# A change to a kernel

A Trainium2 kernel in Tile for eight cores. Each change is traced through the code before it is run; then its result is given, and at the end why.

## The inputs

From the reference program:

~~~python
D_MODEL = 1024
BATCH = 1
SEQ = 256
DEPTH = 2
D_FF = 2816
D_MIX = D_MODEL
POOL_CH = D_MIX // 2
POOL_WINDOWS = (2, 4, 8, 16)
POOL_GROUPS = len(POOL_WINDOWS)
POOL_GC = POOL_CH // POOL_GROUPS
CONV_CH = D_MIX - POOL_CH
CONV_WIDTH = 31
AB_IN = POOL_CH + 2 * CONV_CH
SGU_CH = D_MIX
SGU_HEADS = 8
SGU_HC = SGU_CH // SGU_HEADS
CHUNK = 128
N_EVEN = (DEPTH + 1) // 2
N_ODD = DEPTH // 2
EPS = 1e-6
kernel_name = "hybrid_pool_conv_sgu_macaron"
_drawn_inputs = setup_float32
def setup_float32(seed: int = 0) -> dict:
    key = jax.random.key(0)
    ks = iter(jax.random.split(key, 32))
    def nrm(shape, scale):
        return jax.random.normal(next(ks), shape, jnp.float32) * scale
    def gain(shape):
        return 1.0 + nrm(shape, 0.05)
    return {
        "x": nrm((BATCH, SEQ, D_MODEL), 1.0),
        "ffn1_norm": gain((DEPTH, D_MODEL)),
        "ffn1_w_in": nrm((DEPTH, D_MODEL, 2 * D_FF), D_MODEL ** -0.5),
        "ffn1_w_out": nrm((DEPTH, D_FF, D_MODEL), D_FF ** -0.5),
        "mix_norm": gain((DEPTH, D_MODEL)),
        "ffn2_norm": gain((DEPTH, D_MODEL)),
        "ffn2_w_in": nrm((DEPTH, D_MODEL, 2 * D_FF), D_MODEL ** -0.5),
        "ffn2_w_out": nrm((DEPTH, D_FF, D_MODEL), D_FF ** -0.5),
        "ab_w_in": nrm((N_EVEN, D_MODEL, AB_IN), D_MODEL ** -0.5),
        "pool_w": nrm((N_EVEN, POOL_GROUPS, POOL_GC, POOL_GC), POOL_GC ** -0.5),
        "pool_b": nrm((N_EVEN, POOL_GROUPS, POOL_GC), 0.02),
        "pool_scale": 0.5 + nrm((N_EVEN, POOL_CH), 0.05),
        "conv_w": nrm((N_EVEN, CONV_WIDTH, CONV_CH), CONV_WIDTH ** -0.5),
        "conv_b": nrm((N_EVEN, CONV_CH), 0.02),
        "conv_ln_g": gain((N_EVEN, CONV_CH)),
        "conv_ln_b": nrm((N_EVEN, CONV_CH), 0.02),
        "ab_w_out": nrm((N_EVEN, D_MIX, D_MODEL), D_MIX ** -0.5),
        "sgu_w_in": nrm((N_ODD, D_MODEL, 2 * SGU_CH), D_MODEL ** -0.5),
        "sgu_ln_g": gain((N_ODD, SGU_CH)),
        "sgu_ln_b": nrm((N_ODD, SGU_CH), 0.02),
        "sgu_w": nrm((N_ODD, SGU_HEADS, CHUNK, CHUNK), CHUNK ** -0.5),
        "sgu_b": 1.0 + nrm((N_ODD, SGU_HEADS, CHUNK), 0.05),
        "sgu_w_out": nrm((N_ODD, SGU_CH, D_MODEL), SGU_CH ** -0.5),
        "final_norm": gain((D_MODEL,)),
    }
def setup_float32(seed=0):
    import zlib
    import numpy as np
    out = dict(_drawn_inputs(seed))
    spreads = {}
    factors = {'pool_b': 7.805,
     'conv_b': 3.172,
     'conv_ln_b': 6.462,
     'sgu_ln_g': 3.727,
     'sgu_ln_b': 8.0,
     'sgu_b': 3.485}
    for name, (base, spread) in spreads.items():
        noise = np.random.default_rng([zlib.crc32(name.encode()), seed]).standard_normal(out[name].shape)
        drawn = base * np.exp(spread * noise) if base else spread * noise
        out[name] = __import__('jax').numpy.asarray(drawn.astype(out[name].dtype))
    for name, factor in factors.items():
        out[name] = (out[name] * factor).astype(out[name].dtype)
    return out
def setup_inputs():
    return {k: jnp.asarray(v).astype(jnp.bfloat16) for k, v in setup_float32(0).items()}
~~~

## The kernel

This version passes the check below. Parts that the changes do not touch are left out, as marked.

~~~python
import ml_dtypes
import numpy as np
import concourse.bass as bass
from concourse import mybir
EIGHT = ("core_a", "core_b", "hbm")
BF = mybir.dt.bfloat16
F32 = mybir.dt.float32
AF = mybir.ActivationFunctionType
OP = mybir.AluOpType
D, FF, FS = 1024, 2816, 352
MT = [128, 128, 96]
EPS = 1e-6
WINDOWS = (2, 4, 8, 16)
def input_shard_spec():
    return {
# ... lines 16 to 19 left out
        "sgu_ln_g": (None, EIGHT),
        "sgu_ln_b": (None, EIGHT),
        "sgu_b": (None, EIGHT, None),
        "conv_w": (None, None, EIGHT),
        "conv_b": (None, EIGHT),
        "conv_ln_g": (None, EIGHT),
        "conv_ln_b": (None, EIGHT),
        "pool_w": (None, ("core_a", "core_b"), "hbm", None),
        "pool_b": (None, ("core_a", "core_b"), None),
        "pool_scale": (None, ("core_a", "core_b")),
    }
def band_matrices():
    t = np.arange(128)
    out = np.zeros((4, 128, 3, 128), np.float32)
    for g, w in enumerate(WINDOWS):
        for tt in range(128):
            lo = max(0, tt - w + 1)
            out[g, lo : tt + 1, 0, tt] = 1.0 / min(tt + 1, w)
            out[g, lo : tt + 1, 1, tt] = 1.0 / w
            for s in range(tt - w + 1, 0):
                out[g, 128 + s, 2, tt] = 1.0 / w
        out[g, t, 0, t] -= 1.0
        out[g, t, 1, t] -= 1.0
    return out.reshape(4 * 128, 384)
def kernel(tc, ins, outs):
    nc = tc.nc
    E = mybir.EngineType
    out = outs[0]
    groups = [list(range(8))]
    npbf = ml_dtypes.bfloat16
    sel_np = np.tile(np.eye(16, dtype=np.float32), (8, 1))
    st2_np = np.tile(np.eye(64, dtype=np.float32), (2, 1)) * 0.5
    const_d = nc.inline_tensor(
        np.concatenate([np.eye(128, dtype=np.float32), sel_np, 0.5 * sel_np, st2_np], axis=1).astype(npbf),
        name="k_consts")
    band_d = nc.inline_tensor(band_matrices().astype(npbf), name="k_bands")
# ... lines 56 to 62 stand in the diff
            for l in range(6):
                for n in range(2):
                    recv_a2a[h, l, n] = P.tile([128, 512], BF, name=f"ra{h}{l}{n}")
                    recv_ag[h, l, n] = P.tile([128, 128, 4], BF, name=f"rg{h}{l}{n}")
                    shared += [recv_a2a[h, l, n][:], recv_ag[h, l, n][:]]
                recv_rt[h, l] = P.tile([128, 1], F32, name=f"rt{h}{l}")
                shared.append(recv_rt[h, l][:])
            for m in range(2):
                recv_st[h, m] = P.tile([128, 8, 6], F32, name=f"rs{h}{m}")
                shared.append(recv_st[h, m][:])
        n_cc = 2 * (6 * 5 + 2)
        xt = [P.tile([128, D], BF, name=f"xt{h}") for h in range(2)]
        xown = P.tile([32, D], BF, name="xown")
# ... lines 76 to 80 left out
        prm0 = P.tile([40, 128], BF, name="prm0")
        prm1 = P.tile([32, 128], BF, name="prm1")
        band = P.tile([128, 3, 128], BF, name="band")
        win, wout = {}, {}
        for l in (0, 2, 3, 5):
            win[l] = P.tile([128, 8, 2, FS], BF, name=f"win{l}")
            wout[l] = P.tile([128, 3, D], BF, name=f"wout{l}")
        wab = P.tile([128, 8, 192], BF, name="wab")
        wabo_p = P.tile([128, D], BF, name="wabo_p")
        wabo_c = P.tile([64, D], BF, name="wabo_c")
        poolw = P.tile([64, 128], BF, name="poolw")
        wsg = P.tile([128, 8, 2, 128], BF, name="wsg")
# ... lines 93 to 96 left out
        convb_row = P.tile([1, 64], BF, name="convb_row")
        ones_col = P.tile([128, 1], BF, name="ones_col")
        ones_row = P.tile([1, 128], BF, name="ones_row")
        warm = P.tile([128, 512], BF, name="warm")
        mhalf = P.tile([128, 1], F32, name="mhalf")
        gvA = P.tile([128, 16], F32, name="gvA")
        gvec = P.tile([128, 40], F32, name="gvec")
        gv1 = P.tile([128, 32], F32, name="gv1")
        pbh = P.tile([128, 1], F32, name="pbh")
        gbuf = P.tile([128, 288], BF, name="gbuf")
        cdiag = P.tile([128, 16, 64], BF, name="cdiag")
        wT = P.tile([128, 128], BF, name="wT")
        tsg = P.tile([128, 128], F32, name="tsg")
        junk = P.tile([128, 1], F32, name="junk")
        SP = nc.sync
        ACT = nc.scalar
        def ffn_src(l):
            i, nm = {0: (0, "ffn1"), 2: (0, "ffn2"), 3: (1, "ffn1"), 5: (1, "ffn2")}[l]
            return ins[nm + "_w_in"][i], ins[nm + "_w_out"][i]
        def dma(o, i):
            return SP.dma_start(out=o, in_=i)
        def load_win(l, k):
            src = ffn_src(l)[0][k * 128:(k + 1) * 128, :].rearrange("p (g f) -> p g f", g=2)
            return dma(win[l][:, k, :, :], src[:, :, bass.ds(pid * FS, FS)])
        def load_wout(l, j):
            m = MT[j]
            return dma(wout[l][:m, j, :], ffn_src(l)[1][j * 128:j * 128 + m, :])
        def load_wab(lo, sec):
            src = ins["ab_w_in"][0].rearrange("(k p) f -> p k f", p=128)
            return dma(wab[:, :, lo:lo + 64], src[:, :, bass.ds(pid * 64 + sec, 64)])
        def loads_for(l):
            th = []
            if l == 4:
                src = ins["sgu_w_in"][0].rearrange("(k p) (g f) -> p k g f", p=128, g=2)
                for k in range(8):
                    th.append(lambda k=k: dma(wsg[:, k, :, :], src[:, k, :, bass.ds(pid * 128, 128)]))
                th.append(lambda: dma(wsgo[:], ins["sgu_w_out"][0]))
                th.append(lambda: dma(sgw[:], ins["sgu_w"][0, 0]))
                th.append(lambda: dma(sgb_row[:], ins["sgu_b"][0]))
                th.append(lambda: dma(sgbb[:], ins["sgu_ln_b"][0, :].partition_broadcast(128)))
            else:
                for k in range(8):
                    th.append(lambda k=k: load_win(l, k))
                for j in range(3):
# ... lines 141 to 159 stand in the diff
                return gvA[:, o:o + 8]
            o = {1: 0, 2: 16, 4: 8, 5: 24, 6: 32}[l]
            return gvec[:, o:o + 8]
        with tc.manual_schedule(engines={E.PE, E.DVE, E.Activation, E.Pool, E.SP}), \
                tc.collective(replica_groups=groups, shared_outs=shared, sems=n_cc) as cc:
            sem_i = [0]
            def next_sem():
                sem_i[0] += 1
                return cc.sems[sem_i[0] - 1]
            def a2a(dst, src):
                s = next_sem()
                inc = cc.remote_dma_broadcast_einops(
                    dst[:], src[:], remote_sem=s, rearrange="R (S p) f -> S (R p) f")
                cc.wait_inc(s, inc, acquire=[dst[:]])
            def allgather(dst, src, pat):
                s = next_sem()
                inc = cc.remote_dma_broadcast_einops(dst[:], src[:], remote_sem=s, repeat=pat)
                cc.wait_inc(s, inc, acquire=[dst[:]])
            def rsqrt(src, m, tagn):
                r = W.tile([m, 1], F32, name="rs" + tagn, tag="rs" + tagn, bufs=4)
                nc.gpsimd.tensor_tensor(r[:], src, mhalf[:m, :], OP.pow)
                return r
# ... lines 182 to 189 stand in the diff
            nc.vector.memset(mhalf[:], -0.5)
            nc.vector.memset(ones_col[:], 1.0 / 1024.0)
            nc.vector.memset(ones_row[:], 1.0)
            nc.vector.memset(prm1[:], 0.0)
            nc.vector.memset(gbuf[:], 0.0)
            nc.vector.memset(junk[:], 0.0)
            ACT.activation(junk[:], mhalf[:], AF.Silu)
            for k in range(8):
                load_win(0, k)
            dma(xt[1][:], ins["x"][0, 128:256, :])
            for j in range(3):
# ... lines 201 to 224 stand in the diff
                    nc.tensor.matmul(pw[:, :cols], warm[:, 0:128], warm[:, :cols], start=True, stop=True)
            def prm_setupA():
                pt = psum("u", [128, 16], BF)
                nc.tensor.transpose(pt[:], prmA[:, :], ident[0:16, 0:16])
                nc.vector.tensor_copy(gvA[:], pt[:])
            def prm_setup0():
                pt = psum("u", [128, 40], BF)
                nc.tensor.transpose(pt[:], prm0[:, :], ident[0:40, 0:40])
                nc.vector.tensor_copy(gvec[:], pt[:])
            def prm_setup1():
                pt = psum("u", [128, 32], BF)
                nc.tensor.transpose(pt[:], prm1[:, :], ident[0:32, 0:32])
                nc.vector.tensor_copy(gv1[:], pt[:])
                nc.vector.tensor_scalar(pbh[:], gv1[:, 0:1], 0.5, None, OP.mult)
                nc.vector.tensor_tensor(
                    cdiag[:], st2.unsqueeze(1).to_broadcast([128, 16, 64]),
                    gv1[:, 16:32].unsqueeze(2).to_broadcast([128, 16, 64]), OP.mult)
            def start(h):
                ss = W.tile([128, 1], F32, name="ss")
                sq = W.tile([128, D], BF, name="sqs", bufs=1)
                ACT.activation(sq[:], xt[h][:], AF.Square, accum_out=ss[:])
                pts = []
                for n, tag in ((0, "sel"), (1, "o1")):
                    xn[h, 0, n] = P.tile([128, 128, 4], BF, name=f"xn0{h}{n}")
                    pt = psum(tag, [128, 4, 128], BF)
                    pts.append(pt)
                    for b in range(4):
                        nc.tensor.transpose(pt[:, b, :], xt[h][:, (4 * n + b) * 128:(4 * n + b + 1) * 128], ident)
                nc.vector.tensor_tensor(
                    xn[h, 0, 0][:].rearrange("p t k -> p k t"), pts[0][:],
                    G(0)[:, 0:4].unsqueeze(2).to_broadcast([128, 4, 128]), OP.mult)
                nc.vector.tensor_tensor(
                    xn[h, 0, 1][:].rearrange("p t k -> p k t"), pts[1][:],
                    G(0)[:, 4:8].unsqueeze(2).to_broadcast([128, 4, 128]), OP.mult)
                ms = W.tile([128, 1], F32, name="ms1")
                nc.vector.tensor_scalar(ms[:], ss[:], 1.0 / D, EPS, OP.mult, OP.add)
                rtok[h, 0] = rsqrt(ms[:], 128, "1")
            def start_own():
                pt = psum("sel", [128, 8, 32], BF)
# ... lines 264 to 268 left out
            def out_steps(h, l, parts):
                po = {}
                def mm(j, last):
                    lhs, rhs = parts(j)
                    for n in range(2):
                        if j == 0:
                            po[n] = psum(f"o{n}", [128, 512])
                        m_ = nc.tensor.matmul(po[n][:], lhs, rhs[:, n * 512:(n + 1) * 512],
                                              start=j == 0, stop=last)
                        if last:
                            sb = W.tile([128, 512], BF, name=f"part{h}{n}")
                            if n == 0:
                                ACT.copy(sb[:], po[n][:])
# ... lines 282 to 288 stand in the diff
                sl = sel[1.0 if l in (1, 4) else 0.5]
                def p1(n):
                    if n == 0:
                        st["xnew"] = P.tile([128, 8, 16], F32, name=f"xr{h}{l}")
                        st["sq"] = W.tile([128, 8, 16], BF, name="sq")
                    xnew = st["xnew"]
                    ks = slice(4 * n, 4 * n + 4)
                    pss = psum("sel", [128, 4, 16])
                    for b in range(4):
                        nc.tensor.matmul(pss[:, b, :], recv_a2a[h, l, n][:, b * 128:(b + 1) * 128],
                                         sl, start=True, stop=True)
                    nc.vector.tensor_tensor(xnew[:, ks, :], xres[h][:, ks, :], pss[:], OP.add)
                    xs = P.tile([128, 16, 4], BF, name=f"xsend{h}{l}{n}")
                    nc.vector.tensor_tensor(xs[:].rearrange("p t k -> p k t"), xnew[:, ks, :],
                                            G(l + 1)[:, ks].unsqueeze(2).to_broadcast([128, 4, 16]), OP.mult)
                    allgather(recv_ag[h, l, n], xs, "R p t k -> S p (R t) k")
                    xn[h, l + 1, n] = recv_ag[h, l, n]
                    if n == 1:
                        xres[h] = xnew
                        ACT.activation(st["sq"][:], xnew[:], AF.Square)
                def p2():
                    pst = psum("u", [16, 1])
                    for b in range(8):
                        nc.tensor.matmul(pst[:], st["sq"][:, b, :], ones_col[:], start=b == 0, stop=b == 7)
                    ms = W.tile([16, 1], F32, name="ms")
                    nc.vector.tensor_scalar(ms[:], pst[:], EPS, None, OP.add)
# ... lines 315 to 333 stand in the diff
                def tr(c):
                    m = MT[c]
                    pt, s = st[c]
                    hh = W.tile([128, 128], BF, name="hh", bufs=3)
                    nc.vector.scalar_tensor_tensor(hh[:, :m], pt[:, 1, :], rtok[h, l][:], s[:, :m], OP.mult, OP.mult)
                    pT = psum("u", [m, 128], BF)
                    nc.tensor.transpose(pT[:], hh[:, :m], ident)
                    if c == 1:
                        ACT.copy(ht[:m, c, :], pT[:])
                    else:
# ... lines 344 to 350 stand in the diff
                                             start=k == 0, stop=k == 7)
# ... lines 352 to 372 stand in the diff
                st = {}
# ... lines 374 to 383 stand in the diff
                    th = W.tile([128, 64], F32, name="th")
                    ACT.activation(th[:], pt[:, 64:128], AF.Tanh, scale=rh[:])
                    ar = W.tile([128, 64], F32, name="ar")
                    nc.vector.tensor_scalar(ar[:], pt[:, 0:64], r[:], None, OP.mult)
                    utok[h] = P.tile([128, 64], BF, name=f"utok{h}")
                    ACT.activation(utok[h][:], pt[:, 128:192], AF.Copy, scale=r[:])
                    gt = W.tile([128, 2, 64], BF, name="gt")
                    nc.vector.scalar_tensor_tensor(
                        gt[:], th[:].unsqueeze(1).to_broadcast([128, 2, 64]), 1.0,
                        ar[:].unsqueeze(1).to_broadcast([128, 2, 64]), OP.add, OP.mult)
                    st["gt"] = gt
                def tr():
                    pT = psum("u", [128, 128], BF)
                    nc.tensor.transpose(pT[:], st["gt"][:].rearrange("p a b -> p (a b)"), ident)
                    nc.vector.tensor_copy(gbuf[0:64, cols], pT[0:64, :])
                    ACT.copy(gbuf[64:128, colu], pT[64:128, :])
                def pool():
                    pp = psum("u", [64, 128])
                    if h == 0:
                        mm = nc.tensor.matmul(pp[:], utok[0][:], band[:, 0, :], start=True, stop=True)
# ... lines 404 to 425 stand in the diff
                    nc.tensor.matmul(pm[:], poolw[:], st["pl"][:], start=True, stop=True)
                    mp = W.tile([128, 128], BF, name="mp")
                    nc.vector.tensor_scalar(mp[:], pm[:], pbh[:], gv1[:, 1:2], OP.add, OP.mult)
                    st["mp"] = mp
                def ln():
                    mv = W.tile([128, 2], F32, name="mv")
                    nc.vector.bn_aggr(mv[:], recv_st[h, 0][:].rearrange("p r s -> p (r s)"))
                    ve = W.tile([128, 1], F32, name="ve")
                    nc.vector.tensor_scalar(ve[:], mv[:, 1:2], EPS, None, OP.add)
                    r = rsqrt(ve[:], 128, "v")
                    st["ln"] = (mv, r)
                def ln2():
                    mv, r = st["ln"]
                    yn = W.tile([128, 64], BF, name="yn")
                    nc.vector.tensor_scalar(yn[:], st["y"][:], mv[:, 0:1], r[:], OP.subtract, OP.mult)
                    pt = psum("u", [64, 128], BF)
                    nc.tensor.transpose(pt[:], yn[:], ident)
                    mc = W.tile([64, 128], BF, name="mc")
# ... lines 444 to 453 stand in the diff
                pt = psum("u", [128, 128], BF)
                nc.tensor.transpose(pt[:], msk[:], ident)
                nc.vector.tensor_copy(wT[:], pt[:])
                p2_ = psum("u", [128, 128])
                nc.tensor.matmul(p2_[:], sgbb[:], wT[:], start=True, stop=False)
                nc.tensor.matmul(p2_[:], ones_row[:], sgb_row[:], start=False, stop=True)
                nc.vector.tensor_copy(tsg[:], p2_[:])
            def sgu_front(h):
# ... lines 462 to 471 stand in the diff
                    nc.vector.bn_stats(bst[:], v[:])
                    allgather(recv_st[h, 1], bst, "R p s -> S p R s")
                    u = W.tile([128, 128], BF, name="usg")
                    ACT.activation(u[:], pt[:, 0, :], AF.Gelu, scale=rtok[h, l][:])
                    if h == 1:
                        ACT.activation(junk[:], mhalf[:], AF.Silu)
                    st["v"], st["u"] = v, u
                def tu():
                    pT = psum("u", [128, 128], BF)
                    nc.tensor.transpose(pT[:], st["u"][:], ident)
                    uT = W.tile([128, 128], BF, name="uT")
                    nc.vector.tensor_copy(uT[:], pT[:])
                    st["uT"] = uT
                def ln():
                    mv = W.tile([128, 2], F32, name="mv")
                    nc.vector.bn_aggr(mv[:], recv_st[h, 1][:].rearrange("p r s -> p (r s)"))
                    ve = W.tile([128, 1], F32, name="ve")
                    nc.vector.tensor_scalar(ve[:], mv[:, 1:2], EPS, None, OP.add)
                    st["ln"] = (mv, rsqrt(ve[:], 128, "v"))
                def mixm():
# ... lines 492 to 508 stand in the diff
                def one(n):
                    pt = psum(f"o{n}", [128, 4, 128], BF)
                    for b in range(4):
                        nc.tensor.transpose(pt[:, b, :], xk(h, 6, 4 * n + b), ident)
                    flat = pt[:].rearrange("p a b -> p (a b)")
                    cs = slice(512 * n, 512 * n + 512)
                    if n == 0:
                        nc.vector.tensor_scalar(osb[:, cs], flat, rtok[h, 6][:], None, OP.mult)
# ... lines 517 to 523 stand in the diff
                    if l == 1:
                        f = ab_front(h)
                    elif l == 4:
                        f = sgu_front(h)
                    else:
# ... lines 529 to 573 stand in the diff
~~~

## The check

Each version is built for the chip and then run in the instruction-level simulator with its race detector on. The run must end, and the outputs must be finite and agree with the reference within bounds. A version can fail by a data race, a semaphore race, a deadlock, NaN or inf, wrong values, a read of memory that it has not written, or a refusal by the build. The simulator fills memory that was never written with NaN and refuses most reads of bytes that still belong to an earlier tile. Tile gives a tile its slot at its first write; tiles of one tag take their slots in the order in which the code first writes them, while other ready work may be reordered; a deadlock over slots is found when the kernel is built. The race detector takes semaphore waits and drains, with what follows from them, as order. Queue order serves between TensorE's matmuls and transposes, except in the row-tile case below; on another engine it does not order a compute instruction's write after an earlier compute instruction's read, whatever the distance. It also counts as data races, when nothing orders them, two engines on one PSUM bank and 32-partition quadrant, reads included; two matmuls from different row tiles of one tiling mode into one bank and quadrant; and two Pool instructions in which different Q7 cores both read or both write the same 16 partitions, the cores being counted from each operand's start partition. A wait on an engine's compute instruction covers its earlier compute instructions. Most reads of SBUF or PSUM bytes last written under another tensor's name are refused, padding included.

## Change 1, to the kernel above

~~~diff
--- before.py
+++ after.py
@@ -56,7 +56,7 @@
     with tc.sbuf_pool(name="sb", bufs=1) as P, tc.sbuf_pool(name="wk", bufs=2) as W, \
             tc.psum_pool(name="ps", bufs=1) as PP:
         def psum(tag, shape, dt=F32):
-            return PP.tile(shape, dt, tag=tag, name="ps_" + tag, bufs=2 if tag in "gu" else 1)
+            return PP.tile(shape, dt, tag=tag, name="ps_" + tag, bufs=2 if tag == "u" else 1)
         recv_a2a, recv_ag, recv_st, recv_rt = {}, {}, {}, {}
         shared = []
         for h in range(2):
@@ -141,19 +141,9 @@
                     th.append(lambda j=j: load_wout(l, j))
             return th
         queue = loads_for(2) + loads_for(3) + loads_for(4) + loads_for(5)
-        def pump(after, n=1):
-            last_mm.append(after)
-            for _ in range(n):
-                if queue:
-                    d = queue.pop(0)()
-                    tc.add_manual_dep(
-                        d.ins, after.ins.name,
-                        mybir.DependencyInfo(mybir.DependencyClass.Sync, mybir.DependencyReason.DATA),
-                        reason="pace")
-        last_mm = []
-        def need(l):
-            while len(queue) > {0: 99, 1: 99, 2: 34, 3: 23, 4: 11, 5: 0}[l]:
-                pump(last_mm[-1])
+        def op(eng):
+            return lambda d, o, *deps: (eng, d, o, deps)
+        PE, DVE, AC, PO, DMA = (op(e) for e in ("PE", "DVE", "ACT", "PO", "DMA"))
         def G(l):
             if l in (0, 3):
                 o = {0: 0, 3: 8}[l]
@@ -182,8 +172,8 @@
             xn, xres, rtok = {}, {}, {}
             def xk(h, l, k):
                 return xn[h, l, k // 4][:, :, k % 4]
-            dma(xt[0][:], ins["x"][0, 0:128, :])
             pid = SP.partition_id()
+            ACT.dma_start(out=xt[0][:], in_=ins["x"][0, 0:128, :])
             ACT.dma_start(out=prmA[:], in_=ins["ffn1_norm"][:, :].rearrange("l (k p) -> (l k) p", p=128))
             ACT.dma_start(out=consts[:], in_=const_d[:, :])
             nc.vector.memset(warm[:], 0.0)
@@ -201,24 +191,31 @@
                 load_wout(0, j)
             for h in range(2):
                 dma(xown[h * 16:(h + 1) * 16, :], ins["x"][0, bass.ds(pid * 16 + h * 128, 16), :])
-            for r, nm in ((0, "mix_norm"), (16, "ffn2_norm")):
-                dma(prm0[r:r + 16, :], ins[nm][:, :].rearrange("l (k p) -> (l k) p", p=128))
-            dma(prm0[32:40, :], ins["final_norm"][:].rearrange("(k p) -> k p", p=128))
-            load_wab(0, 512)
-            load_wab(64, 1024)
-            load_wab(128, 0)
-            dma(prm1[0:1, :], ins["pool_b"][0])
-            dma(prm1[1:2, :], ins["pool_scale"][:, :])
-            dma(prm1[2:3, 0:64], ins["conv_ln_g"][:, :])
-            dma(prm1[3:4, 0:64], ins["conv_ln_b"][:, :])
-            dma(prm1[4:5, :], ins["sgu_ln_g"][:, :])
-            dma(prm1[16:31, :], ins["conv_w"][0, 0:30, :].rearrange("(j s) c -> j (s c)", s=2))
-            dma(prm1[31:32, 0:64], ins["conv_w"][0, 30:31, :])
-            dma(convb_row[:], ins["conv_b"][:, :])
-            dma(band[:], band_d[bass.ds((pid // 2) * 128, 128), :].rearrange("p (m t) -> p m t", m=3))
-            dma(poolw[:], ins["pool_w"][0, 0])
-            dma(wabo_p[:], ins["ab_w_out"][0, bass.ds((pid // 2) * 128, 128), :])
-            dma(wabo_c[:], ins["ab_w_out"][0, bass.ds(pid * 64 + 512, 64), :])
+            small = [
+                (prm0[0:16, :], ins["mix_norm"][:, :].rearrange("l (k p) -> (l k) p", p=128)),
+                (prm0[16:32, :], ins["ffn2_norm"][:, :].rearrange("l (k p) -> (l k) p", p=128)),
+                (prm0[32:40, :], ins["final_norm"][:].rearrange("(k p) -> k p", p=128)),
+                None, None, None,
+                (prm1[0:1, :], ins["pool_b"][0]),
+                (prm1[1:2, :], ins["pool_scale"][:, :]),
+                (prm1[2:3, 0:64], ins["conv_ln_g"][:, :]),
+                (prm1[3:4, 0:64], ins["conv_ln_b"][:, :]),
+                (prm1[4:5, :], ins["sgu_ln_g"][:, :]),
+                (prm1[16:31, :], ins["conv_w"][0, 0:30, :].rearrange("(j s) c -> j (s c)", s=2)),
+                (prm1[31:32, 0:64], ins["conv_w"][0, 30:31, :]),
+                (convb_row[:], ins["conv_b"][:, :]),
+                (band[:], band_d[bass.ds((pid // 2) * 128, 128), :].rearrange("p (m t) -> p m t", m=3)),
+                (poolw[:], ins["pool_w"][0, 0]),
+                (wabo_p[:], ins["ab_w_out"][0, bass.ds((pid // 2) * 128, 128), :]),
+                (wabo_c[:], ins["ab_w_out"][0, bass.ds(pid * 64 + 512, 64), :])]
+            secs = [(0, 512), (64, 1024), (128, 0)]
+            for it in small:
+                if it is None:
+                    load_wab(*secs.pop(0))
+                else:
+                    dma(*it)
+            for th in queue:
+                th()
             def dummies(n, cols=512):
                 pw = psum("dm", [128, 512])
                 for _ in range(n):
@@ -282,7 +279,6 @@
                             else:
                                 nc.vector.tensor_copy(sb[:], po[n][:])
                             a2a(recv_a2a[h, l, n], sb)
-                    pump(m_)
                 return mm
             def back(h, l):
                 st = {}
@@ -315,19 +311,23 @@
                     r = rsqrt(ms[:], 16, "16")
                     allgather(recv_rt[h, l], r, "R p o -> S (R p) o")
                     rtok[h, l + 1] = recv_rt[h, l]
-                return [("P1a", lambda: p1(0), 0.1, "Oy", 1.9), ("P1b", lambda: p1(1), 0.1, "Oy", 2.2),
-                        ("P2", p2, 0.2, "P1b", 0.65)]
+                return [("P1a", lambda: p1(0), [PE(.09, "S0", "A0"), DVE(.42, "xs0", "S0"), DMA(.36, "X0", "xs0")]),
+                        ("P1b", lambda: p1(1), [PE(.09, "S1", "A1"), DVE(.42, "xs1", "S1"), DMA(.36, "X1", "xs1"),
+                                                AC(.2, "sq", "xs1")]),
+                        ("P2", p2, [PE(.21, "pst", "sq"), DVE(.07, "ms", "pst"), PO(.51, "pw", "ms"),
+                                    DMA(.01, "R", "pw")])]
             def ffn_front(h, l):
                 ht = W.tile([128, 3, 128], BF, name=f"ht{h}")
                 st = {}
                 def proj(c, pt=None):
                     m = MT[c]
                     if pt is None:
-                        pt = psum("g", [128, 2, m])
+                        if c == 0:
+                            st["g"] = psum(f"g{h}", [128, 512])
+                        pt = st["g"][:, (c % 2) * 256:(c % 2) * 256 + 2 * m].rearrange("p (g m) -> p g m", g=2)
                         for k in range(8):
-                            mm = nc.tensor.matmul(pt[:], xk(h, l, k), win[l][:, k, :, c * 128:c * 128 + m],
+                            mm = nc.tensor.matmul(pt, xk(h, l, k), win[l][:, k, :, c * 128:c * 128 + m],
                                                   start=k == 0, stop=k == 7)
-                        pump(mm)
                     s = W.tile([128, 128], BF, name="silu", bufs=4)
                     ACT.activation(s[:, :m], pt[:, 0, :], AF.Silu, scale=rtok[h, l][:])
                     st[c] = (pt, s)
@@ -344,7 +344,7 @@
                         nc.vector.tensor_copy(ht[:m, c, :], pT[:])
                 o = out_steps(h, l, lambda j: (ht[:MT[j], j, :], wout[l][:MT[j], j, :]))
                 def first():
-                    pts = [psum(t, [128, 2, MT[c]]) for c, t in enumerate(("g", "g", "o0"))]
+                    pts = [psum(t, [128, 2, MT[c]]) for c, t in enumerate(("g0", "g1", "o0"))]
                     for k in range(8):
                         for c in range(3):
                             nc.tensor.matmul(pts[c][:], xk(h, l, k), win[l][:, k, :, c * 128:c * 128 + MT[c]],
@@ -352,21 +352,25 @@
                     for c in range(3):
                         proj(c, pts[c])
                 if (h, l) == (0, 0):
-                    c0 = [("C2", first, 3.0, None, 0)]
-                    c1 = []
-                    c2 = []
-                else:
-                    c0 = [("C0", lambda: proj(0), 1.05, "P1b", 2.0)]
-                    c1 = [("C1", lambda: proj(1), 1.05, "C0", 0)]
-                    c2 = [("C2", lambda: proj(2), 0.8, "C1", 0)]
-                t0 = "C0" if c1 else "C2"
-                t1 = "C1" if c1 else "C2"
-                return (c0 + c1 + [("T0", lambda: tr(0), 0.07, t0, 0.85)] + c2
-                        + [("T1", lambda: tr(1), 0.07, t1, 0.85),
-                           ("O0", lambda: o(0, False), 0.53, "T0", 0.4),
-                           ("T2", lambda: tr(2), 0.07, "C2", 0.75),
-                           ("O1", lambda: o(1, False), 0.53, "T1", 0.4),
-                           ("Oy", lambda: o(2, True), 0.53, "T2", 0.4)])
+                    front = [("CF", first, [PE(3.0, "c2")])]
+                    return front + [(f"T{c}", lambda c=c: tr(c), []) for c in range(3)] + [
+                        ("O0", lambda: o(0, False), []), ("O1", lambda: o(1, False), []),
+                        ("Oy", lambda: o(2, True), [AC(.48, "p0"), DVE(.6, "p1"), DMA(.36, "A0", "p0"),
+                                                    DMA(.36, "A1", "p1")])]
+                fr = []
+                for c, d in enumerate((1.05, 1.05, .79)):
+                    fr.append((f"C{c}", lambda c=c: proj(c),
+                               [PE(d / 2, "ca", "X0"), PE(d / 2, f"c{c}", "X1"), AC(.25, f"s{c}", f"c{c}", "R")]))
+                tt = []
+                for c in range(3):
+                    cp = (AC if c == 1 else DVE)(.15, f"ht{c}", f"tp{c}")
+                    tt.append((f"T{c}", lambda c=c: tr(c),
+                               [DVE(.26, f"hh{c}", f"s{c}"), PE(.07, f"tp{c}", f"hh{c}"), cp]))
+                oo = [("O0", lambda: o(0, False), [PE(.53, "o0", "ht0")]),
+                      ("O1", lambda: o(1, False), [PE(.53, "o1", "ht1")]),
+                      ("Oy", lambda: o(2, True), [PE(.53, "oy", "ht2"), AC(.48, "p0", "oy"), DVE(.6, "p1", "oy"),
+                                                  DMA(.36, "A0", "p0"), DMA(.36, "A1", "p1")])]
+                return [fr[0], fr[1], tt[0], fr[2], tt[1], oo[0], tt[2], oo[1], oo[2]]
             utok = {}
             def ab_front(h):
                 l = 1
@@ -374,10 +378,10 @@
                 cols = slice(30 + h * 128, 158 + h * 128)
                 colu = slice(29 + h * 128, 157 + h * 128)
                 def proj():
-                    pt = psum("g", [128, 192])
+                    st["g"] = psum(f"g{h}", [128, 512])
+                    pt = st["g"][:, 0:192]
                     for k in range(8):
-                        mm = nc.tensor.matmul(pt[:], xk(h, l, k), wab[:, k, :], start=k == 0, stop=k == 7)
-                    pump(mm)
+                        mm = nc.tensor.matmul(pt, xk(h, l, k), wab[:, k, :], start=k == 0, stop=k == 7)
                     r = rtok[h, l]
                     rh = W.tile([128, 1], F32, name="rh")
                     nc.vector.tensor_scalar(rh[:], r[:], 0.5, None, OP.mult)
@@ -404,22 +408,20 @@
                     else:
                         nc.tensor.matmul(pp[:], utok[1][:], band[:, 1, :], start=True, stop=False)
                         mm = nc.tensor.matmul(pp[:], utok[0][:], band[:, 2, :], start=False, stop=True)
-                    pump(mm)
                     pl = W.tile([64, 128], BF, name="pl")
                     ACT.copy(pl[:], pp[:])
                     st["pl"] = pl
                 def conv():
-                    py = psum("g", [128, 64])
-                    nc.tensor.matmul(py[:], ones_row[:], convb_row[:], start=True, stop=False)
+                    py = st["g"][:, 256:320]
+                    nc.tensor.matmul(py, ones_row[:], convb_row[:], start=True, stop=False)
                     for j in range(16):
                         o = h * 128 + 2 * j
-                        mm = nc.tensor.matmul(py[:], gbuf[:, o:o + 128], cdiag[:, j, :], start=False, stop=j == 15)
-                    pump(mm)
+                        mm = nc.tensor.matmul(py, gbuf[:, o:o + 128], cdiag[:, j, :], start=False, stop=j == 15)
                     bst = P.tile([128, 6], F32, name=f"bst{h}0")
-                    nc.vector.bn_stats(bst[:], py[:])
+                    nc.vector.bn_stats(bst[:], py)
                     allgather(recv_st[h, 0], bst, "R p s -> S p R s")
                     ysb = W.tile([128, 64], F32, name="ysb")
-                    ACT.copy(ysb[:], py[:])
+                    ACT.copy(ysb[:], py)
                     st["y"] = ysb
                 def mix():
                     pm = psum("u", [128, 128])
@@ -444,10 +446,19 @@
                     ACT.activation(mc[:], pt[:], AF.Silu, bias=gv1[0:64, 3:4], scale=gv1[0:64, 2:3])
                     st["mc"] = mc
                 o = out_steps(h, l, lambda j: (st["mc"][:], wabo_c[:]) if j else (st["mp"][:], wabo_p[:]))
-                return [("C0", proj, 0.8, "P1b", 2.0), ("T", tr, 0.07, "C0", 1.0), ("pool", pool, 0.1, "C0", 0.8),
-                        ("conv", conv, 0.57, "T", 0.45), ("mix", mix, 0.07, "pool", 0.5),
-                        ("ln", ln, 0.0, "conv", 1.7), ("O0", lambda: o(0, False), 0.53, "mix", 0.6),
-                        ("ln2", ln2, 0.07, "ln", 1.2), ("Oy", lambda: o(1, True), 0.53, "ln2", 0.6)]
+                return [("C0", proj, [PE(.4, "ca", "X0"), PE(.4, "c0", "X1"), DVE(.07, "rh", "R"),
+                                      AC(.2, "th", "c0", "rh"), DVE(.19, "ar", "c0"), AC(.2, "ut", "c0"),
+                                      DVE(.2, "gt", "th", "ar")]),
+                        ("T", tr, [PE(.07, "tp", "gt"), DVE(.13, "g0", "tp"), AC(.16, "g1", "tp")]),
+                        ("conv", conv, [PE(.6, "cv", "g0", "g1"), DVE(.13, "bs", "cv"), DMA(.07, "B", "bs"),
+                                        AC(.1, "y", "cv")]),
+                        ("pool", pool, [PE(.1, "pp", "ut"), AC(.16, "pl", "pp")]),
+                        ("mix", mix, [PE(.07, "pm", "pl"), DVE(.32, "mp", "pm")]),
+                        ("O0", lambda: o(0, False), [PE(.53, "o0", "mp")]),
+                        ("ln", ln, [DVE(.12, "mv", "B"), DVE(.07, "ve", "mv"), PO(.51, "rv", "ve")]),
+                        ("ln2", ln2, [DVE(.22, "yn", "rv"), PE(.07, "yt", "yn"), AC(.34, "mc", "yt")]),
+                        ("Oy", lambda: o(1, True), [PE(.53, "oy", "mc"), AC(.48, "p0", "oy"), DVE(.6, "p1", "oy"),
+                                                    DMA(.36, "A0", "p0"), DMA(.36, "A1", "p1")])]
             def sgu_setup():
                 msk = W.tile([128, 128], BF, name="msk")
                 nc.gpsimd.affine_select(msk[:], sgw[:], [[-1, 128]], OP.is_ge, 0.0, base=0, channel_multiplier=1)
@@ -462,10 +473,10 @@
                 l = 4
                 st = {}
                 def proj():
-                    pt = psum("g", [128, 2, 128])
+                    st["g"] = psum(f"g{h}", [128, 512])
+                    pt = st["g"][:, 0:256].rearrange("p (g m) -> p g m", g=2)
                     for k in range(8):
-                        mm = nc.tensor.matmul(pt[:], xk(h, l, k), wsg[:, k, :, :], start=k == 0, stop=k == 7)
-                    pump(mm)
+                        mm = nc.tensor.matmul(pt, xk(h, l, k), wsg[:, k, :, :], start=k == 0, stop=k == 7)
                     v = W.tile([128, 128], F32, name="v")
                     ACT.activation(v[:], pt[:, 1, :], AF.Gelu, scale=rtok[h, l][:])
                     bst = P.tile([128, 6], F32, name=f"bst{h}1")
@@ -492,17 +503,22 @@
                     mv, r = st["ln"]
                     vn = W.tile([128, 128], BF, name="vn")
                     nc.vector.tensor_scalar(vn[:], st["v"][:], mv[:, 0:1], r[:], OP.subtract, OP.mult)
-                    pm = psum("g", [128, 128])
-                    mm = nc.tensor.matmul(pm[:], vn[:], wT[:], start=True, stop=True)
-                    pump(mm)
+                    pm = st["g"][:, 256:384]
+                    mm = nc.tensor.matmul(pm, vn[:], wT[:], start=True, stop=True)
                     z = W.tile([128, 128], F32, name="z")
-                    nc.vector.scalar_tensor_tensor(z[:], pm[:], gv1[:, 4:5], tsg[:], OP.mult, OP.add)
+                    nc.vector.scalar_tensor_tensor(z[:], pm, gv1[:, 4:5], tsg[:], OP.mult, OP.add)
                     zu = W.tile([128, 128], BF, name="zu")
                     nc.vector.tensor_tensor(zu[:], z[:], st["uT"][:], OP.mult)
                     st["zu"] = zu
                 o = out_steps(h, l, lambda j: (st["zu"][:], wsgo[:]))
-                return [("C0", proj, 1.05, "P1b", 2.0), ("tu", tu, 0.07, "C0", 0.9), ("ln", ln, 0.0, "C0", 2.3),
-                        ("mixm", mixm, 0.07, "ln", 1.2), ("Oy", lambda: o(0, True), 0.53, "mixm", 0.8)]
+                return [("C0", proj, [PE(.53, "ca", "X0"), PE(.53, "c0", "X1"), AC(.25, "v", "c0", "R"),
+                                      DVE(.2, "bs", "v"), DMA(.07, "B", "bs"), AC(.25 + 1.4 * h, "u", "c0")]),
+                        ("tu", tu, [PE(.07, "ut", "u"), DVE(.13, "uT", "ut")]),
+                        ("ln", ln, [DVE(.12, "mv", "B"), DVE(.07, "ve", "mv"), PO(.51, "rv", "ve")]),
+                        ("mixm", mixm, [DVE(.26, "vn", "rv"), PE(.07, "pm", "vn"), DVE(.26, "z", "pm"),
+                                        DVE(.2, "zu", "z", "uT")]),
+                        ("Oy", lambda: o(0, True), [PE(.53, "oy", "zu"), AC(.48, "p0", "oy"), DVE(.6, "p1", "oy"),
+                                                    DMA(.36, "A0", "p0"), DMA(.36, "A1", "p1")])]
             def final(h):
                 r = {}
                 osb = P.tile([128, D], BF, name=f"osb{h}")
@@ -517,7 +533,8 @@
                     else:
                         ACT.activation(osb[:, cs], flat, AF.Copy, scale=rtok[h, 6][:])
                     dma(out[0, h * 128:(h + 1) * 128, cs], osb[:, cs])
-                return [("F0", lambda: one(0), 0.27, "P1b", 2.0), ("F1", lambda: one(1), 0.27, "P1b", 2.1)]
+                return [("F0", lambda: one(0), [PE(.27, "f0", "X0"), DVE(.4, "q0", "f0", "R")]),
+                        ("F1", lambda: one(1), [PE(.27, "f1", "X1"), AC(.57, "q1", "f1", "R")])]
             def stream(h):
                 s = []
                 for l in range(6):
@@ -529,45 +546,69 @@
                         f = ffn_front(h, l)
                     b = back(h, l)
                     if (h, l) == (0, 0):
-                        b = [("own", start_own, 0.3, None, 0)] + b + [("prm1", prm_setup1, 0.1, None, 0)]
+                        b = [("own", start_own, [PE(.3, "own")])] + b
+                    if (h, l) == (1, 0):
+                        b = [("prm1", prm_setup1, [PE(.07, "pr"), DVE(1.4, "pd", "pr")])] + b
                     if (h, l) == (1, 3):
-                        f = f[:-1] + [("sg", sgu_setup, 0.3, None, 0)] + f[-1:]
-                        f.append(("tab", lambda: ACT.activation(junk[:], mhalf[:], AF.Gelu), 0.0, None, 0))
-                    for name, fn, d, dep, lat in f + b:
-                        s.append((name, l, fn, d, dep, lat))
-                for name, fn, d, dep, lat in final(h):
-                    s.append((name, 6, fn, d, dep, lat))
+                        f = f[:-1] + [("sg", sgu_setup, [PE(.07, "g1"), DVE(.13, "g2", "g1"), PE(.2, "g3", "g2"),
+                                                         DVE(.2, "g4", "g3")])] + f[-1:]
+                        f.append(("tab", lambda: ACT.activation(junk[:], mhalf[:], AF.Gelu), [AC(1.4, "tab")]))
+                    s += [(name, l, fn, ops) for name, fn, ops in f + b]
+                s += [(name, 6, fn, ops) for name, fn, ops in final(h)]
                 return s
-            def run(streams, t0):
-                pe = 0.0
-                pos = [0, 0]
-                done = [dict(), dict()]
-                while pos[0] < len(streams[0]) or pos[1] < len(streams[1]):
+            LAT = {("PE", "DVE"): .2, ("PE", "ACT"): .2, ("ACT", "DVE"): .12, ("ACT", "PE"): .12, ("DVE", "PE"): .16,
+                   ("DVE", "ACT"): .12, ("DVE", "DVE"): .13, ("DVE", "PO"): .16, ("PO", "DVE"): .1,
+                   ("DVE", "DMA"): .5, ("ACT", "DMA"): .5, ("PO", "DMA"): .7, ("DMA", "PE"): .7, ("DMA", "DVE"): .7,
+                   ("DMA", "ACT"): .35}
+            def simulate(ops, clock, done):
+                clock, done = dict(clock), dict(done)
+                pe = None
+                for eng, d, o, deps in ops:
+                    t = clock[eng]
+                    for x in deps:
+                        if x in done:
+                            te, et = done[x]
+                            t = max(t, te + LAT.get((et, eng), 0.0))
+                    if pe is None and (eng == "PE" or not any(x[0] == "PE" for x in ops)):
+                        pe = t
+                    clock[eng] = t + d
+                    done[o] = (t + d, eng)
+                return pe if pe is not None else 0.0, clock, done
+            def run(streams):
+                clock = dict(PE=0.0, DVE=0.0, ACT=0.0, PO=0.0, DMA=0.0)
+                pos = [0] * len(streams)
+                done = [dict() for _ in streams]
+                owner = None
+                while True:
                     cand = []
-                    for h in range(2):
-                        if pos[h] == len(streams[h]):
-                            continue
-                        name, l, fn, d, dep, lat = streams[h][pos[h]]
-                        ready = t0[h]
-                        if dep is not None and dep in done[h]:
-                            ready = max(ready, done[h][dep] + lat)
-                        cand.append((max(ready, pe), ready, l, h))
-                    start_t, ready, l, h = min(cand)
-                    name, l, fn, d, dep, lat = streams[h][pos[h]]
-                    gap = start_t - pe
-                    if gap > 0.5 and 0 < l < 6:
-                        dummies(int((gap - 0.2) / 0.27))
-                    if name in ("C0", "sg"):
-                        need(l + 1 if name == "sg" else l)
+                    for h, q in enumerate(streams):
+                        if pos[h] < len(q):
+                            name, l, fn, ops = q[pos[h]]
+                            if name[0] in "OF" and owner not in (None, h):
+                                continue
+                            pe, c, dn = simulate(ops, clock, done[h])
+                            bias = .3 if name[0] == "P" else 0.0
+                            cand.append((max(pe - bias, clock["PE"]), l, h, pe, c, dn))
+                    if not cand:
+                        return
+                    _, l, h, pe, c, dn = min(cand, key=lambda x: x[:3])
+                    name, l, fn, ops = streams[h][pos[h]]
+                    gap = pe - clock["PE"]
+                    if gap > .35 and l < 6 and any(x[0] == "PE" for x in ops):
+                        dummies(int((gap - .2) / .066), 128)
                     fn()
+                    if name[0] == "O":
+                        owner = None if name == "Oy" else h
                     pos[h] += 1
-                    pe = start_t + d
-                    done[h][name] = pe
-            dummies(9)
+                    clock, done[h] = c, dn
+            dummies(6)
             prm_setupA()
             start(0)
             f0 = stream(0)
-            f0.pop(0)[2]()
+            for _ in range(4):
+                f0.pop(0)[2]()
             start(1)
+            for _ in range(3):
+                f0.pop(0)[2]()
             prm_setup0()
-            run([f0, stream(1)], [0.0, 1.0])
+            run([f0, stream(1)])
~~~

### Trace

1. Hunks in order.
 - `psum`: tag "g" with two buffers goes; only "u" keeps two.
 - `pump`/`need` are replaced by `op`, a descriptor maker.
 - The load of `xt[0]` moves from SP to the ACT queue, after `pid`.
 - The small loads become a list with three `None` slots for `load_wab`; then the whole `queue` is issued.
 - `pump` leaves `out_steps`; `back` returns op lists.
 - `ffn_front` uses one bank `g{h}` in halves, and `first` uses g0, g1, o0.
 - `ab_front` puts the projection at columns 0:192 and the conv at 256:320; `sgu_front` uses 0:256 and 256:384.
 - `final` gets op lists.
 - `stream` moves "prm1" from stream 0 to stream 1; `run` becomes a simulated list scheduler.
 - The start-up pops four steps, runs `start(1)`, then pops three.

2. PSUM count: u 2, g0, g1, o0, o1, sel, dm one each gives 8 banks of 2 KiB. `[128, 512]` F32 is exactly 2 KiB. It fits.

3. Does sharing a bank spoil accumulation? In `proj`, C0 writes 0:256, C1 writes 256:512, C2 writes 0:192. Each loop of 8 ends before the next `start=True`, so the cleared bits belong to finished groups; the Trainium skill's PSUM page says bits are cleared, not data. C2 overwrites C0's half, but the list `fr[0], fr[1], tt[0], fr[2]` puts T0's DVE read before it. Two engines on this bank lie within one tensor, a pair that Tile orders. No fault shows here.

4. Does `first` hold o0 too long? T2 reads it, and the new list has T0, T1, T2 before O0. `start(1)` takes "sel" and "o1" after T2, and DVE reads both there before O0 writes o1. Closed by the order of pops: 4, `start(1)`, 3.

5. Loads: `pid` is formed before `load_win(0, k)`. `small` has three `None`s and `secs` three entries. `prm1` is memset before its DMAs. The loaders in `queue` that use `l` capture it as the argument of `loads_for`. All weights have their own tiles, so issuing early overwrites nothing.

6. The moved setup. `prm_setup1` is the printed writer of `gv1`, `pbh` and `cdiag`. The readers in stream 0 at l = 1 are `conv` (`cdiag[:, j, :]`), `mix` (`pbh`, `gv1[:, 1:2]`) and `ln2`. Formerly "prm1" closed `b` of (0, 0), so it always preceded stream 0's layer 1. Now it stands in `if (h, l) == (1, 0)`, after stream 1's seven FFN steps C0, C1, T0, C2, T1, O0, T2, O1, Oy (nine, in fact). Nothing ties stream 0's conv to it: the op "conv" depends on `"g0", "g1"` only. Does the scheduler nevertheless reach prm1 first? It has to be run by hand.

7. `run([f0, stream(1)])`, with f0 beginning at own; all clocks 0, done empty, key `max(pe - bias, clock["PE"]), l, h`.
 - own (h0) wins on h: PE .30.
 - P1a (h0), tie on h: PE .39; xs0 from .59 to 1.01; X0 from 1.51 to 1.87.
 - P1b (h0): PE .48; xs1 from 1.01 to 1.43; X1 from 1.93 to 2.29; sq from 1.55 to 1.75.
 - P2 would start at 1.87, key 1.57; stream 1's C0 has key .48 and wins: PE 1.53; ACT s0 from 1.75 to 2.00.
 - C1 (h1), key 1.53 against 1.57: PE 2.58; s1 from 2.78 to 3.03.
 - P2 key 2.58; T0 (h1) has hh0 from 2.12 to 2.38, then PE at 2.58. The tie goes to h0. P2: PE 2.79; ms from 2.99 to 3.06; pw from 3.22 to 3.73; R from 4.43 to 4.44.

8. Continuing, stream 0 is now in layer 1.
 - C0 (h0): X0 + .7 = 2.57, so PE at 2.79. T0 (h1): hh0 from 3.06 to 3.32, PE at 3.48. C0 wins. PE 3.59; rh waits for R + .7 = 5.14, to 5.21; th from 5.33 to 5.53; ar to 5.40; ut to 5.73; gt from 5.65 to 5.85.
 - T (h0): gt + .16 = 6.01. T0 (h1): the DVE clock is 5.85, hh0 to 6.11, PE at 6.27. T wins: PE 6.08; g0 from 6.28 to 6.41; g1 from 6.28 to 6.44.
 - conv (h0): max(6.41 + .16, 6.44 + .12) = 6.57. T0 (h1): hh0 from 6.41 to 6.67, PE at 6.83. conv wins.
 Stream 1 has issued only C0 and C1. `owner` is None and does not bar conv. So `conv` is traced seven FFN steps ahead of prm1.

9. Consequence. `nc.tensor.matmul(py, gbuf[:, o:o + 128], cdiag[:, j, :], ...)` at j = 0 reads `cdiag` when no instruction has written it. `manual_schedule` lists PE and DVE, and Tile derives dependencies from earlier accesses; a write traced later can only be ordered after the read, never ahead of it. The tile has also had no first write, hence no slot. Could an unseen line write it? The omitted lines are declarations and part of `start_own`; the printed writer is `prm_setup1`, whose only printed call is the moved entry.

10. Would a small error in the sums rescue it? The choices at 6.01 and 6.57 beat T0 by about .26 each. Winning T0 once would still leave C2, T1, O0, T2, O1 and Oy to issue before prm1. The finding does not hang on one tie.

11. Remaining places. `sgu_setup` reads `gv1` nowhere; its `tsg` and `wT` are written in stream 1 at l = 3 just before Oy. Stream 0's `mixm` at l = 4 reads them, with the same lack of a tie; this was so before too, and it would come after the conv. In `run`, an "Oy" with no O0 (sgu) leaves owner None, and the "F" steps come last, so no stream is stranded.

12. Weighing. The sharing of banks, the tag count and the moved loads close. The read of `cdiag` before any write is fixed by a deterministic Python loop at trace time, on every run, and it is met before any later doubt about `tsg`. Forecast: the version is stopped by a read of memory not yet written, rather than by the NaN that such bytes would yield.

Verdict before the run: it reads memory that it has not written, or goes out of bounds (chance of passing: 5 in 100).

### Result

The version read memory that it had not written, or went out of bounds.

~~~text
concourse.bass_interp.WorkerFailure: Worker process crashed during simulation: 1 (exit code 1), 2 (exit code 1), 3 (exit code 1), 5 (exit code 1), 6 (exit code 1), 7 (exit code 1), 8 (exit code 1)
Worker 1 raised RuntimeError: Attempt to read data for sbuf tensor cdiag_202 (id: 105) accessed memory that's uninitialized
(The other workers' errors are in this exception's `raised`, and on stderr.)
~~~

## Trying a fix

Steps 6 to 9 found it: `cdiag_202` is the `cdiag` tile that stream 0's "conv" reads before stream 1's "prm1" writes it. The setup must return to stream 0, ahead of layer 1. `tsg` and `wT` have the same missing tie, so "sg" moves too.

~~~diff
--- before.py
+++ after.py
@@ -548,9 +548,10 @@
                     if (h, l) == (0, 0):
                         b = [("own", start_own, [PE(.3, "own")])] + b
-                    if (h, l) == (1, 0):
-                        b = [("prm1", prm_setup1, [PE(.07, "pr"), DVE(1.4, "pd", "pr")])] + b
-                    if (h, l) == (1, 3):
+                    if (h, l) == (0, 0):
+                        b = b + [("prm1", prm_setup1, [PE(.07, "pr"), DVE(1.4, "pd", "pr")])]
+                    if (h, l) == (0, 3):
                         f = f[:-1] + [("sg", sgu_setup, [PE(.07, "g1"), DVE(.13, "g2", "g1"), PE(.2, "g3", "g2"),
                                                          DVE(.2, "g4", "g3")])] + f[-1:]
+                    if (h, l) == (1, 3):
                         f.append(("tab", lambda: ACT.activation(junk[:], mhalf[:], AF.Gelu), [AC(1.4, "tab")]))
                     s += [(name, l, fn, ops) for name, fn, ops in f + b]
~~~

List order now puts "prm1" before every layer 1 step of stream 0, and "sg" before its `mixm`, whatever the modelled times. Stream 1 still has no list tie to either, nor to `utok[0]`, but it trails by most of a layer. PSUM stays at eight banks, and no tile or semaphore is added. The remaining risk is a fault in the shared `g{h}` banks or the reordered steps that the first error hid. Chance of passing: 82 in 100.

The patched version passed the check.

The pass confirms that, with these moves, every read that the check judges meets a write. It does not test the sg hunk alone, nor does it show that `tsg` and `wT` were ever read early; the patched version was not run on a chip. The patch cures the fault in stream 0 and keeps the rest of change 1. It gives up "prm1" and "sg" as stream 1 steps. Stream 1's readers, and its reads of `utok[0]` and of the `gbuf` columns that stream 0 writes, still rely on the cost order.

## Why change 1 failed

The dependencies that Tile derives from accesses come only from those already traced, so by them a write traced later cannot be placed ahead of a read. That rule comes from Tile's tracing; the rule against unwritten reads is the checker's.

The earlier kernel kept "prm1" at the end of stream 0's layer 0, where list position put it ahead of that stream's conv whatever the costs.

A chip would be harmed: the conv would multiply by whatever bytes lie in SBUF (not run).

The trace in hindsight. Steps 6 to 8 decided it and hold. Step 6 corrects its own "seven" to nine, though steps 8 and 9 were reached with stream 1 at C1 either way.

Step 9's account of the left-out lines is a guess, and its "hence no slot" led to no build refusal: the read reached simulation.

The failing run settles that no unseen line writes `cdiag` first. It does not test step 11's doubt about `tsg` and `wT`. The patched version does not have that doubt for stream 0, since "sg" now stands in stream 0's own layer 3.

To carry over. When a setup step is moved between two streams that a cost-driven Python scheduler interleaves, check, in the order in which the scheduler issues the steps, that each tile it writes is traced before the first reader in every stream. List position gives this within one stream whatever the costs; between streams an order that comes from estimated times alone is the same on every run, but it has to be checked again when a cost or a step changes.
